# A change to a kernel

A Trainium2 kernel in raw Bass. Each change is traced through the code before it is run; then its result is given, and at the end why.

## The inputs

From the reference program:

~~~python
D_MODEL = 1024
BATCH = 1
SEQ = 256
DEPTH = 2
HEAD_DIM = 64
RET_DIM = D_MODEL // 4
RET_HEADS = RET_DIM // HEAD_DIM
RET_CHUNK = 128
SSD_DIM = D_MODEL // 2
SSD_HEADS = SSD_DIM // HEAD_DIM
SSD_GROUPS = 2
SSD_STATE = 64
SSD_CONV = 4
SSD_CHUNK = 128
SSD_CONV_DIM = SSD_DIM + 2 * SSD_GROUPS * SSD_STATE
SWA_DIM = D_MODEL // 4
SWA_HEADS = SWA_DIM // HEAD_DIM
SWA_KV_HEADS = 2
SWA_KV_DIM = SWA_KV_HEADS * HEAD_DIM
WINDOW = 128
REL_BUCKETS = 32
REL_MAX_DIST = WINDOW
MIX_DIM = RET_DIM + SSD_DIM + SWA_DIM
IN_SIZES = (RET_DIM, RET_DIM, RET_DIM, RET_DIM,
            SSD_DIM, SSD_CONV_DIM, SSD_HEADS,
            SWA_DIM, SWA_KV_DIM, SWA_KV_DIM)
IN_DIM = sum(IN_SIZES)
D_FF = 2816
N_EXPERTS = 8
TOP_K = 2
D_FF_EXPERT = 3584
N_DENSE = (DEPTH + 1) // 2
N_MOE = DEPTH // 2
DEEPNORM_ALPHA = (2 * DEPTH) ** 0.25
DEEPNORM_BETA = (8 * DEPTH) ** -0.25
LN_EPS = 1e-5
CHUNK = 64
N_MEM = 256
MLSTM_HEADS = 4
MLSTM_WIDTH = D_MODEL
QKV_BLOCK = 4
MLSTM_CONV = 4
def setup_inputs(seed=0):
    out = dict(first_inputs(seed))
    for name, value in second_inputs(seed + 1).items():
        if name != "x":
            out[name + "_2"] = value
    return out
def setup_inputs(seed=0):
    import zlib
    import numpy as np
    out = dict(_drawn_inputs(seed))
    spreads = {}
    factors = {'conv_b': 3.517,
     'ssd_norm_w': 2.783,
     'sinks': 7.304,
     'router_b': 4.965,
     'ml_conv_b_2': 3.308,
     'ml_norm_g_2': 6.043,
     'ml_skip_2': 8.0,
     'cv_ln_g_2': 4.883,
     'cv_ln_b_2': 5.718,
     'cv_b_pw_2': 3.518,
     'norm_x_2': 8.0,
     'norm_mem_2': 8.0,
     'norm_ffn_2': 2.706,
     'ffn_b_up_2': 2.691,
     'ffn_dw_b_2': 2.776,
     'final_norm_2': 2.786}
    for name, (base, spread) in spreads.items():
        noise = np.random.default_rng([zlib.crc32(name.encode()), seed]).standard_normal(out[name].shape)
        drawn = base * np.exp(spread * noise) if base else spread * noise
        out[name] = __import__('jax').numpy.asarray(drawn.astype(out[name].dtype))
    for name, factor in factors.items():
        out[name] = (out[name] * factor).astype(out[name].dtype)
    return out
~~~

## The kernel

This version passes the check below. Parts that the changes do not touch are left out, as marked.

~~~python
import math
import numpy as np
import concourse.bass as bass
from concourse import mybir
from contextlib import ExitStack
F32 = mybir.dt.float32
F32R = mybir.dt.float32r
I32 = mybir.dt.int32
ACT = mybir.ActivationFunctionType
ALU = mybir.AluOpType
AX = mybir.AxisListType.X
AP = bass.AP
D = 1024
S = 256
# ... lines 15 to 80 left out
N_PAIRS = 11
def downs(p):
    if p < N_PAIRS - 2:
        return (p - 1,) if p else ()
    return {N_PAIRS - 2: (), N_PAIRS - 1: (N_PAIRS - 3,), N_PAIRS: (N_PAIRS - 2, N_PAIRS - 1)}[p]
def u_ffn(wg, wu, wd, up0, key):
    out = []
    for p in range(N_PAIRS + 1):
        if p < N_PAIRS:
# ... lines 90 to 157 left out
def emit_program(nc, ctx, A, out):
# ... lines 159 to 177 left out
    PS = ctx.enter_context(nc.psum_tensor("PS", [128, 8, 512], F32))
# ... lines 179 to 215 left out
    par0, par, par_late = sig("par0", 16), sig("par", 16), sig("par_late", 16)
# ... lines 217 to 224 left out
    pe_ada, dve_ada = sig("pe_ada"), sig("dve_ada")
# ... lines 226 to 275 left out
    ring, slot_of, before, held = [0, 1], [], [], {}
# ... lines 277 to 305 left out
    def load(s, i):
        if before[i] is not None:
            s.wait_ge(*(used if before[i] in whole else lo)(before[i]))
        elif slot_of[i] in (2, 3):
            s.wait_ge(*dve_ada("step", ADA1 - 1))
            s.wait_ge(*pe_ada("sum", 2))
        elif slot_of[i] == NRAW + 4:
            s.wait_ge(*dve_ada("step", 7))
# ... lines 314 to 318 left out
    def split_hi(a):
        n = cursor["hi"]
        cursor["hi"] += 1
        if n < len(halved):
            i = halved[n]
            a.wait_ge(*raw[slot_of[i]](i))
            if n >= NH:
                a.wait_ge(*used(halved[n - NH]))
            a.activation(HI[:, n % NH, 0:size(i)], raw_at(i), ACT.Copy).then_inc(*hi.up(i))
    def split_lo(v):
        m = cursor["lo"]
        cursor["lo"] += 1
        if m < len(halved):
            i = halved[m]
            n = size(i)
            v.wait_ge(*hi(i))
            v.tensor_tensor(LO[:, m % NH, 0:n], raw_at(i), HI[:, m % NH, 0:n].bitcast(F32), ALU.subtract).then_inc(
                *lo.up(i))
# ... lines 337 to 516 left out
    def ada_load(s, m):
        l, b, k, c0, cols, sl, slot, acc, prev, _ = ADA[m]
        if prev is not None:
            s.wait_ge(*dve_ada("step", prev))
# ... lines 521 to 524 left out
    def ada_step(v, m):
# ... lines 526 to 528 left out
        if k == 0:
# ... lines 530 to 532 left out
            v.tensor_scalar(o, slot, pcol("c", 0), None, ALU.mult).then_inc(*dve_ada.up("step", m))
        else:
            v.wait_ge(*dve_ada("step", m - 1))
            v.scalar_tensor_tensor(o, slot, pcol("c", k), o, ALU.mult, ALU.add).then_inc(*dve_ada.up("step", m))
    def pe_ada_first(t, bank):
        acc = ADA[ADA_OF[0]][7]
        t.wait_ge(*dve_ada("step", ADA_OF[0]))
        for q in range(4):
            b = bank + q % 2
            if q > 1:
                t.wait_ge(*dve_ada("sum", 0, q - 2))
            turn(t, [(PS[:, b, 128 * j:128 * j + 128], acc[:, 512 * q + 128 * j:512 * q + 128 * j + 128])
                     for j in range(4)]).then_inc(*pe_ada.up("turn", 0, q))
    def dve_ada_first(v, bank):
        for q in range(4):
            v.wait_ge(*pe_ada("turn", 0, q))
            v.tensor_reduce(MOD[:, 0, 4 * q:4 * q + 4], PS[:, bank + q % 2, :].rearrange("p (a n) -> p a n", a=4), AX,
                            ALU.add).then_inc(*dve_ada.up("sum", 0, q))
        v.wait_ge(*dve_ada.last())
        v.tensor_tensor(MOD[:, 0, 0:16], MOD[:, 0, 0:16], pcols("b_ada0", 16, 0), ALU.add).then_inc(*dve_ada.up())
        v.wait_ge(*dve_ada.last())
        v.tensor_scalar(MOD[:, 0, 8:16], MOD[:, 0, 8:16], 1.0, None, ALU.add).then_inc(*dve_ada.up("mod", 0))
    def pe_ada_sum(t, n, bank):
        acc = ADA[ADA_OF[n]][7]
        t.wait_ge(*dve_ada("step", ADA_OF[n]))
# ... lines 558 to 560 left out
    def dve_ada_sum(v, n, bank):
        l, b = ADA[ADA_OF[n]][0:2]
        v.wait_ge(*pe_ada("sum", n))
        z = v.tensor_tensor(MOD[:, l, 16 * b:16 * b + 16], PS[:, bank, 0:16], pcols(f"b_ada{l}", 16, 16 * b), ALU.add)
        for q in (8, 16, 32, 40):
            if 16 * b <= q < 16 * b + 16:
                z.then_inc(*dve_ada.up())
                v.wait_ge(*dve_ada.last())
                z = v.tensor_scalar(MOD[:, l, q:q + 8], MOD[:, l, q:q + 8], 1.0, None, ALU.add)
        z.then_inc(*dve_ada.up("mod", n))
# ... lines 571 to 947 left out
    def act_mixer1(a, l):
# ... lines 949 to 973 left out
        if l == 0:
            a.wait_ge(*dve_ada("mod", 0))
# ... lines 976 to 1064 left out
    def dve_mixer1(v, l):
# ... lines 1066 to 1181 left out
        if l == 0:
            dve_ada_sum(v, 1, 3)
# ... lines 1184 to 1245 left out
            v.tensor_tensor(XS[:, k, :], PS[:, 4 + k, :], XS[:, k, :], ALU.add).then_inc(*dve_mix.up())
            v.wait_ge(*act_ev(f"in{l}r2", k))
            v.wait_ge(*dve_mix.last())
            v.tensor_tensor(XS[:, k, :], XS[:, k, :], SZ[:, k, :], ALU.mult).then_inc(*dve_mix.up("gated", l, k))
        split_lo(v)
        ada()
        v.wait_ge(*pool_rs("ssd", l))
        v.tensor_tensor(R[:, :, 256:768].rearrange("p t (g d) -> p t g d", g=2),
                        XS.rearrange("p t (g d) -> p t g d", g=2), view(m4, [2, 2], [1, 2], [0, 256]),
                        ALU.mult).then_inc(*dve_mix.up("ssd", l))
        dve_fm_scaled(v, ("mix", l), [2, 3, 0, 1], X2H, X2L, lambda c: pcol(f"ssd_norm{l}", c - 2) if 2 <= c < 6 else None,
                      MIXED)
        if l == 1:
            dve_combine(v, 1, 0)
            v.wait_ge(*dve_res("combined", 1, 0))
            dve_diag(v, "scale", HSC)
        split_lo(v)
        if l == 1:
            v.wait_ge(*pe_res("rows", "scale", 1))
            dve_diag(v, "shift", HSH)
        split_lo(v)
        if l == 1:
            v.wait_ge(*pe_res("rows", "shift", 1))
            dve_diag(v, "gate", MOD[:, 1, 40:48])
        split_lo(v)
        def last_sum():
            if l == 0:
                dve_ada_sum(v, 2, 1)
                v.wait_ge(*dve_ada("mod", 2))
                dve_combine(v, 0, 0)
        dve_residual(v, l, 0, f"out{l}", last_sum)
    RH3 = X2H[:, :, :].rearrange("p a b -> p (a b)").rearrange("p (s c n) -> p s c n", s=4, c=2)
    RL3 = X2L[:, :, :].rearrange("p a b -> p (a b)").rearrange("p (s c n) -> p s c n", s=4, c=2)
    SG = ar(6144, 2, 512)
    HF = ar(7168, 2, 512)
    PD = ar(4096, 2, 4, 258)
    CV = ar(6160, 2, 4, 256)
    def pe_ffn(t, key, tag, free_g, free_u, done, before_end):
        n = 0
        for p in range(N_PAIRS + 1):
            if p < N_PAIRS:
                for half, nm in ((0, "g"), (1, "u")):
                    i, b = CH[key + nm][p], (p % 2) * 2 + half
                    t.wait_ge(*lo(i))
                    if p > 1:
                        t.wait_ge(*(free_u(p - 2) if half else free_g(p - 2)))
                    if p + half == 0:
                        for q in range(4):
                            t.wait_ge(*dve_fm(tag, "lo", q))
                            mm_fm(t, i, b, X1H, X1L, 0, (2 * q, 2 * q + 1))
                    else:
                        mm_fm(t, i, b, X1H, X1L, 0, range(8))
                    mm_fm(t, i, b, X1H, X1L, 1, range(8)).then_inc(*used.up(i))
                    done(n, p)
                    n += 1
            for q in downs(p):
                i = CH[key + "d"][q]
                t.wait_ge(*lo(i))
                t.wait_ge(*dve_ffn(key, "lo", q))
                if q == N_PAIRS - 1:
                    before_end()
                mm_down(t, i, lambda c: RH3[:, q % 3, c, :], lambda c: RL3[:, q % 3, c, :], [4, 5, 6, 7], q == 0,
                        q == N_PAIRS - 1, key + "d").then_inc(*used.up(i))
                done(n, p)
                n += 1
    def act_hidden(a, key, p, src):
        a.wait_ge(*dve_ffn(key, "hid", p))
        if p > 2:
            a.wait_ge(*used(CH[key + "d"][p - 3]))
        a.activation(RH3[:, p % 3].rearrange("p c n -> p (c n)"), src, ACT.Copy).then_inc(*act_ffn.up(key, "hi", p))
    def dve_hidden(v, key, p, src):
        v.wait_ge(*act_ffn(key, "hi", p))
        v.tensor_tensor(RL3[:, p % 3].rearrange("p c n -> p (c n)"), src,
                        RH3[:, p % 3].rearrange("p c n -> p (c n)").bitcast(F32), ALU.subtract).then_inc(
            *dve_ffn.up(key, "lo", p))
    def ada_of(n):
        return ADA1 + n - (n > 8) - (n > 17) - (n > 26)
    def pe_ffn1(t):
        def done(n, p):
            if n in (9, 18, 28):
# ... lines 1326 to 1331 stand in the diff
        pe_to_fm(t, ("f", 0), X, [2, 3], lambda nb: dve_res("z", 0, 0, nb))
        pe_ffn(t, "ffn", ("f", 0), lambda p: act_ffn("ffn", "silu", p) if p not in (2, 5) else dve_ada("mod", 3 + p // 3),
               lambda p: dve_ffn("ffn", "hid", p), done, before_end)
    def act_ffn1(a):
        a.wait_ge(*dve_res("combined", 0, 0))
        act_fm_biased(a, ("f", 0), [2, 3], ACT.Identity, lambda c: HSC[:, c:c + 1], lambda c: HSH[:, c:c + 1])
        split_hi(a)
        for p in range(N_PAIRS):
            split_hi(a)
            split_hi(a)
            a.wait_ge(*used(CH["ffng"][p]))
            if p > 1:
                a.wait_ge(*dve_ffn("ffn", "hid", p - 2))
            a.activation(SG[:, p % 2, :], PS[:, (p % 2) * 2, :], ACT.Silu).then_inc(*act_ffn.up("ffn", "silu", p))
# ... lines 1346 to 1361 stand in the diff
            v.wait_ge(*act_ffn("ffn", "silu", p))
            v.wait_ge(*used(CH["ffnu"][p]))
            v.tensor_tensor(HF[:, p % 2, :], SG[:, p % 2, :], PS[:, (p % 2) * 2 + 1, :], ALU.mult).then_inc(
                *dve_ffn.up("ffn", "hid", p))
            dve_hidden(v, "ffn", p, HF[:, p % 2, :])
        dve_fm_biased(v, ("f", 0), X1H, X1L)
        split_lo(v)
# ... lines 1369 to 1383 stand in the diff
    m1, den2, CNT = ar(8272, 2), ar(8274, 2), ar(8280, 8)
    PP, PG, PGT = ar(8448, 2, 2, 128), ar(8960, 2, 2, 128), ar(9472, 2, 256)
    SGm, HFm = ar(9984, 2, 512), ar(11008, 2, 512)
    YE = ar(12032, 2, 1024)
    GB2, LG2, LB2 = ar(14080, 1024), ar(15104, 1024), CST[:, C_DEC:C_DEC + 1024]
    CMP, CM2 = ar(9984, 2, 8, 8), ar(10112, 2, 8, 8)
    SCR, SHR = ar(12032, 1024), ar(13056, 1024)
    GH = X1H[:, :, :].rearrange("p a b -> p (a b)").rearrange("p (s c n) -> p s c n", s=2, c=8)
    GL = X1L[:, :, :].rearrange("p a b -> p (a b)").rearrange("p (s c n) -> p s c n", s=2, c=8)
    RHm = X2H[:, :, :].rearrange("p a b -> p (a b)").rearrange("p (s c n) -> p s c n", s=4, c=4)
    RLm = X2L[:, :, :].rearrange("p a b -> p (a b)").rearrange("p (s c n) -> p s c n", s=4, c=4)
    def pe_router(t):
        t.wait_ge(*act_res("rows", "gate", 1))
        for cp in range(4):
            if cp % 2 == 0:
                t.wait_ge(*dve_res("z", 1, 0, cp // 2))
            turn(t, [(PS[:, cp, 256 * ci + 128 * tt:256 * ci + 128 * tt + 128],
                      X[:, tt, 128 * (2 * cp + ci):128 * (2 * cp + ci) + 128])
                     for ci in range(2) for tt in range(2)]).then_inc(*pe_moe.up("xf", cp))
        t.wait_ge(*act_moe("xf", 3))
        t.wait_ge(*misc.all())
        for k in range(2):
            for c in range(8):
                z = t.matmul(PS[:, 0, 8 * k:8 * k + 8], XF[:, c, 128 * k:128 * k + 128], WR[:, c, :], start=(c == 0),
                             stop=(c == 7))
        z.then_inc(*pe_moe.up("logits"))
        t.wait_ge(*dve_moe("picked"))
        t.matmul(PS[:, 1, 0:8], tri, RK[:, 0, :], start=True, stop=True)
        t.matmul(PS[:, 1, 8:16], ones, RK[:, 0, :], start=True, stop=False)
        t.matmul(PS[:, 1, 8:16], tri, RK[:, 1, :], start=False, stop=True)
        t.matmul(PS[:, 1, 16:24], ones, RK[:, 0, :], start=True, stop=False)
        t.matmul(PS[:, 1, 16:24], ones, RK[:, 1, :], start=False, stop=True).then_inc(*pe_moe.up("ranked"))
    def act_router(a):
        a.wait_ge(*dve_res("combined", 1, 0))
        for cp in range(4):
            a.wait_ge(*pe_moe("xf", cp))
            for ci in range(2):
                c = 2 * cp + ci
                z = a.activation(XF[:, c, :], PS[:, cp, 256 * ci:256 * ci + 256], ACT.Identity, bias=HSH[:, c:c + 1],
                                 scale=HSC[:, c:c + 1])
            z.then_inc(*act_moe.up("xf", cp))
        a.wait_ge(*dve_moe("shifted"))
        a.activation(GG, GG, ACT.Exp).then_inc(*act_moe.up("exp"))
    def dve_router(v):
        v.wait_ge(*act_res("rows", "shift", 1))
        v.wait_ge(*dve_res("z", 1, 0, 1))
        for k in range(2):
            z = v.tensor_tensor(HM[:, k, :], X[:, k, :], SCR, ALU.mult)
        z.then_inc(*dve_moe.up())
        v.wait_ge(*dve_moe.last())
        for k in range(2):
            z = v.tensor_tensor(HM[:, k, :], HM[:, k, :], SHR, ALU.add)
        z.then_inc(*dve_moe.up("hm"))
        for cp in (1, 3):
            v.wait_ge(*pe_moe("xf", cp))
        dve_gains(v, 1, 0, 0)
        v.wait_ge(*pe_moe("logits"))
        v.tensor_tensor(LGT, PS[:, 0, 0:16].rearrange("p (k n) -> p k n", k=2), view(rbias, [0, 2], [1, 8]),
                        ALU.add).then_inc(*dve_moe.up())
        v.wait_ge(*dve_moe.last())
        mine, other = view(LGT, [8, 2], [1, 8], [0, 8]), view(LGT, [8, 2], [0, 8], [1, 8])
        low = view(CST[:, C_LOW:C_LOW + 64], [0, 2], [8, 8], [1, 8])
        v.tensor_tensor(CMP, other, mine, ALU.is_gt)
        v.tensor_tensor(CM2, other, mine, ALU.is_equal).then_inc(*dve_moe.up())
        v.wait_ge(*dve_moe.last())
        v.tensor_tensor(CM2, CM2, low, ALU.mult).then_inc(*dve_moe.up())
        v.wait_ge(*dve_moe.last())
        v.tensor_tensor(CMP, CMP, CM2, ALU.add).then_inc(*dve_moe.up())
        v.wait_ge(*dve_moe.last())
        v.tensor_reduce(RK, CMP, AX, ALU.add).then_inc(*dve_moe.up())
        v.wait_ge(*dve_moe.last())
        v.tensor_scalar(RK, RK, 1.5, None, ALU.is_lt).then_inc(*dve_moe.up("picked"))
        v.tensor_reduce(m1, LGT, AX, ALU.max).then_inc(*dve_moe.up())
        v.wait_ge(*dve_moe.last())
        v.tensor_tensor(GG, LGT, view(m1, [1, 2], [0, 8]), ALU.subtract).then_inc(*dve_moe.up("shifted"))
        dve_gains(v, 1, 0, 1)
        v.wait_ge(*act_moe("exp"))
        v.tensor_tensor(GG, GG, RK, ALU.mult).then_inc(*dve_moe.up())
        v.wait_ge(*dve_moe.last())
        v.tensor_reduce(den2, GG, AX, ALU.add).then_inc(*dve_moe.up())
# ... lines 1464 to 2088 left out
    def act_layer2(a, l):
# ... lines 2090 to 2175 left out
        split_hi(a)
        a.wait_ge(*pe_two("den", l))
        a.activation(DN[:, 0:8], PS[:, 2, 0:8], ACT.Abs).then_inc(*act_two.up("den", l))
        ev_bias(f"in2{l}z", 3, SZ2, ACT.Silu, f"b_in{l}", 8)
        split_hi(a)
        for c in range(8):
            z = a.activation(XC[:, c, :], XC[:, c, :], ACT.Copy, scale=pcol(f"ml_skip{l}", c))
        z.then_inc(*act_two.up("skip", l))
        for j in range(2):
            ev_bias(f"in2{l}s", j, GS, ACT.Sigmoid, f"b_in{l}", 32)
            split_hi(a)
        if l == 0:
            act_squares(a, MEM, lambda k, ns: MSQ[:, k, ns], lambda q: mem_in(l, 1), "mem")
        ev_bias(f"in2{l}s", 2, GS, ACT.Sigmoid, f"b_in{l}", 32)
        split_hi(a)
        act_to_fm(a, ("ht", l), X2H, XC)
        ev_bias(f"in2{l}s", 3, GS, ACT.Sigmoid, f"b_in{l}", 32)
        split_hi(a)
        for cp in range(4):
            a.wait_ge(*pe_fm(("mem", l), cp))
            for ci in range(2):
                c = 2 * cp + ci
                z = a.activation(MF[:, c, :], fm_bank([4, 5, 6, 7], cp, ci), ACT.Copy, scale=pcol(f"norm_mem{l}", c))
            z.then_inc(*act_fm.up(("mem", l), cp))
        for j in range(4):
            ev_copy(f"mld{l}", j, YM, places[f"mld{l}", j][0])
            if j == 0:
                split_hi(a)
        def ev_ut(cp):
            a.wait_ge(*pe_two("ut", cp, l))
            a.activation(UT[:, :, 256 * cp:256 * cp + 256], PS[:, 2 + cp % 2, :].rearrange("p (t n) -> p t n", t=2),
                         ACT.Copy).then_inc(*act_two.up("ut", cp, l))
        for j in range(4):
            ev_copy(f"xk{l}", j, KT, places[f"xk{l}", j][0])
        a.wait_ge(*dve_two("ymgate", 3, l))
        for cp in range(4):
            ev_ut(cp)
        act_fm_biased(a, ("ut", l), [2, 3], ACT.Silu, lambda c: pcol(f"cv_ln_g{l}", c), lambda c: pcol(f"cv_ln_b{l}", c), UC)
        for _ in range(3):
            split_hi(a)
        a.wait_ge(*used(CH[f"xv{l}"][3]))
        for q in range(4):
            z = a.activation(VM[:, q // 2, 512 * (q % 2):512 * (q % 2) + 512], PS[:, 4 + q, :], ACT.Copy)
        z.then_inc(*act_two.up("vm", l))
        for j in range(4):
            ev_bias(f"in2{l}t", j, GT, ACT.Sigmoid, f"b_in{l}", 40)
            split_hi(a)
        for j in range(4):
            ev_bias(f"cvp{l}", j, YC, ACT.Identity, f"cv_b_pw{l}", 0)
            a.wait_ge(*dve_two("merged", j, l))
            a.activation(X1H[:, 2 * j:2 * j + 2, :], YM[:, 2 * j:2 * j + 2, :], ACT.Copy).then_inc(
                *act_two.up("merged", j, l))
            split_hi(a)
        for _ in range(3):
            split_hi(a)
        act_squares(a, X, xn, lambda q: dve_two("outx", q, l), "x", l)
        act_fm_scaled(a, ("nx", l), [4, 5, 6, 7], X1H, lambda c: pcol(f"norm_x{l}", c))
        split_hi(a)
        for j in range(4):
            ev_copy(f"xq{l}", j, QTx, j % 2)
            split_hi(a)
        for h in range(4):
            a.wait_ge(*dve_two("xmax", h, l))
            for k in range(2):
                z = a.activation(P4[:, h, 256 * k:256 * k + 256], PS[:, 4 + h, 256 * k:256 * k + 256], ACT.Exp,
                                 bias=ngx[:, 2 * h + k:2 * h + k + 1], scale=0.0625,
                                 accum_out=denx[:, 2 * h + k:2 * h + k + 1])
            z.then_inc(*act_two.up("xexp", h, l))
        for h in range(4):
            a.wait_ge(*pe_two("xpt", h, l))
            a.activation(PTx[:, h, :], PS[:, 2 + h % 2, :], ACT.Copy).then_inc(*act_two.up("xpt", h, l))
        for h in range(4):
            a.wait_ge(*pe_two("xo", h, l))
            a.activation(X2H[:, 2 * h:2 * h + 2, :], PS[:, 4 + h, :].rearrange("p (c n) -> p c n", c=2),
                         ACT.Copy).then_inc(*act_two.up("xo", h, l))
        for _ in range(3):
            split_hi(a)
        act_squares(a, X, xn, lambda q: dve_two("attx", q, l), "ffn", l)
        act_fm_scaled(a, ("nf", l), [4, 5, 6, 7], X1H, lambda c: pcol(f"norm_ffn{l}", c))
        split_hi(a)
# ... lines 2256 to 2264 stand in the diff
                    a.wait_ge(*dve_ffn(key, "conv", p - 2, q))
                for ci in range(2):
# ... lines 2267 to 2281 stand in the diff
            for c, k in taps[:n]:
                v.wait_ge(*(dve_two("tap", c, k - 1, l) if k > 1 else act_two("tap", c // 2, l)))
                v.scalar_tensor_tensor(UC[:, c, :], UP[:, c, k:k + 256], pcol(f"cv_dw_w{l}", 8 * k + c), UC[:, c, :],
                                       ALU.mult, ALU.add).then_inc(*dve_two.up("tap", c, k, l))
            del taps[:n]
        def build(j):
            v.tensor_tensor(view(bd[j], [128, 8], [4, 32], [1, 4]), view(WB[:, 3 * l + j, :], [4, 8], [0, 32], [1, 4]),
                            view(CST[:, C_BD:C_BD + 32], [0, 8], [1, 32], [0, 4]), ALU.mult).then_inc(
                *dve_two.up("bd", j, l))
        def conv4(j):
            v.wait_ge(*act_two("tap4", j, l))
            for k in range(1, 4):
                for c in (2 * j, 2 * j + 1):
                    z = v.scalar_tensor_tensor(XC[:, c, :], XM[:, c, k:k + 256], pcol(f"ml_conv_w{l}", 8 * k + c),
                                               XC[:, c, :], ALU.mult, ALU.add)
                if k < 3:
                    z.then_inc(*dve_two.up())
                    v.wait_ge(*dve_two.last())
            z.then_inc(*dve_two.up("conv4", j, l))
        def glu(j):
            v.wait_ge(*act_ev(f"in2{l}g", j))
            v.tensor_tensor(UP[:, 2 * j:2 * j + 2, 30:286], UP[:, 2 * j:2 * j + 2, 30:286],
                            SGT[:, 2 * (j % 2):2 * (j % 2) + 2, :], ALU.mult).then_inc(*dve_two.up("glu", j, l))
        dve_rms(v, X, XN, "mix", l)
        dve_fm_scaled(v, ("n1", l), [4, 5, 6, 7], X1H, X1L, lambda c: pcol(f"norm_mix{l}", c))
        split_lo(v)
        v.wait_ge(*small_in.all())
        build(2)
        if l == 0:
            split_lo(v)
        build(0)
        build(1)
        for j in range(4):
            conv4(j)
            split_lo(v)
        split_lo(v)
        glu(0)
        split_lo(v)
        conv_taps(20)
        split_lo(v)
        glu(1)
        conv_taps(11)
        split_lo(v)
        conv_taps(11)
        split_lo(v)
        conv_taps(11)
        glu(2)
        split_lo(v)
        conv_taps(12)
        split_lo(v)
        conv_taps(11)
        glu(3)
        split_lo(v)
        conv_taps(25)
        v.wait_ge(*pe_two("gates", 1, 7, l))
        v.tensor_tensor(halves(GA), PS[:, 6:8, 0:8], view(mbg[:, l, :], [0, 2], [1, 8]),
                        ALU.add).then_inc(*dve_two.up("gatesum", l))
        v.wait_ge(*dve_two.last())
        dve_softplus(v, act_two, dve_two, SPF, GA, -1.0, soft, "soft", l,
                     between=(lambda: conv_taps(5), lambda: conv_taps(3)))
        conv_taps(19)
        v.wait_ge(*pe_two("cumsum", l))
        v.tensor_copy(CSF, PS[:, 2, 0:16]).then_inc(*dve_two.up())
        v.wait_ge(*dve_two.last())
        v.tensor_tensor(gates4(Gc), halves(GA)[:, :, 0:4], halves(CSF)[:, :, 4:8], ALU.add).then_inc(*dve_two.up("g", l))
        conv_taps(3)
        split_lo(v)
        v.wait_ge(*pe_two("grow", l))
        v.tensor_copy(GR, PS[0:4, 3, 0:256]).then_inc(*dve_two.up())
        v.wait_ge(*dve_two.last())
        v.tensor_tensor_scan(MR, GR, GR, 0.0, ALU.max, ALU.max).then_inc(*dve_two.up("maxrow", l))
        conv_taps(4)
        v.wait_ge(*pe_two("maxcol", l))
        v.tensor_tensor(gates4(NM), halves(CSF)[:, :, 4:8], PS[:, 2, 16:24].rearrange("p (t h) -> p t h", t=2),
                        ALU.subtract).then_inc(*dve_two.up("norm", l))
        def logs(h):
            b, o = 3 - h // 2, 256 * (h % 2)
            v.wait_ge(*pe_two("maxall", h | 1, l))
            v.scalar_tensor_tensor(EE[:, h, 0:256], negm, Gc[:, h:h + 1], PS[:, b, o:o + 256], ALU.add, ALU.subtract)
            v.scalar_tensor_tensor(EE[:, h, 256:384], negm[:, 0:128], Gc[:, 4 + h:5 + h], PS[:, b, o + 128:o + 256], ALU.add,
# ... lines 2362 to 2437 left out
        conv_taps(10)
        gate_ym(2)
        conv_taps(10)
        gate_ym(3)
        conv_taps(240)
        def ut_stats(i):
            v.wait_ge(*act_two("ut", 2 * i + 1, l))
            for k in range(2):
                z = v.bn_stats(STT[:, k, 6 * i:6 * i + 6], UT[:, k, 512 * i:512 * i + 512])
            return z
        ut_stats(0)
        ut_stats(1).then_inc(*dve_two.up())
        v.wait_ge(*dve_two.last())
        for k in range(2):
            z = v.bn_aggr(MV[:, k, :], STT[:, k, 0:12])
        z.then_inc(*dve_two.up("utvar", 1, l))
        v.wait_ge(*pool_rs("ut", l))
        for k in range(2):
            z = v.tensor_scalar(UT[:, k, :], UT[:, k, :], MV[:, k, 0:1], RS[:, k:k + 1], ALU.subtract, ALU.mult)
        z.then_inc(*dve_two.up("utn", l))
        dve_fm_biased(v, ("ut", l), X2H, X2L, UC)
        for _ in range(7):
            split_lo(v)
        for j in range(4):
            o, ym = YC[:, 2 * j:2 * j + 2, :], YM[:, 2 * j:2 * j + 2, :]
            v.wait_ge(*act_ev(f"in2{l}t", 3))
            v.wait_ge(*act_ev(f"cvp{l}", j))
            v.tensor_tensor(o, o, GT[:, 2 * j:2 * j + 2, :], ALU.mult).then_inc(*dve_two.up())
            v.wait_ge(*dve_two.last())
            v.tensor_tensor(ym, ym, o, ALU.add).then_inc(*dve_two.up("merged", j, l))
            v.wait_ge(*act_two("merged", j, l))
            v.tensor_tensor(X1L[:, 2 * j:2 * j + 2, :], ym, X1H[:, 2 * j:2 * j + 2, :].bitcast(F32),
                            ALU.subtract).then_inc(*dve_two.up("mergedlo", j, l))
            split_lo(v)
        def add_x(key, name):
            for q in range(4):
                xs = X[:, q // 2, 512 * (q % 2):512 * (q % 2) + 512]
                v.wait_ge(*bank_done(key, q))
                v.tensor_tensor(xs, xs, PS[:, 4 + q, :], ALU.add).then_inc(*dve_two.up(name, q, l))
        for _ in range(3):
            split_lo(v)
        add_x(f"out2{l}", "outx")
        dve_rms(v, X, XN, "x", l)
        dve_fm_scaled(v, ("nx", l), [4, 5, 6, 7], X1H, X1L, lambda c: pcol(f"norm_x{l}", c))
        split_lo(v)
        for _ in range(4):
            split_lo(v)
        def highest(h):
            v.wait_ge(*pe_two("xs", h, l))
            v.tensor_reduce(mxx[:, 2 * h:2 * h + 2], PS[:, 4 + h, :].rearrange("p (k n) -> p k n", k=2), AX,
                            ALU.max).then_inc(*dve_two.up())
            v.wait_ge(*dve_two.last())
            v.tensor_scalar(ngx[:, 2 * h:2 * h + 2], mxx[:, 2 * h:2 * h + 2], -0.0625, None, ALU.mult).then_inc(
                *dve_two.up("xmax", h, l))
        def shares(h):
            v.wait_ge(*act_two("xexp", h, l))
            v.reciprocal(denx[:, 2 * h:2 * h + 2], denx[:, 2 * h:2 * h + 2]).then_inc(*dve_two.up())
            v.wait_ge(*dve_two.last())
            for k in range(2):
                pv = P4[:, h, 256 * k:256 * k + 256]
                z = v.tensor_scalar(pv, pv, denx[:, 2 * h + k:2 * h + k + 1], None, ALU.mult)
            z.then_inc(*dve_two.up("xp", h, l))
        highest(0)
        highest(1)
        shares(0)
        highest(2)
        shares(1)
        highest(3)
        shares(2)
        shares(3)
        for h in range(4):
            v.wait_ge(*act_two("xo", h, l))
            v.tensor_tensor(X2L[:, 2 * h:2 * h + 2, :], PS[:, 4 + h, :].rearrange("p (c n) -> p c n", c=2),
                            X2H[:, 2 * h:2 * h + 2, :].bitcast(F32), ALU.subtract).then_inc(*dve_two.up("xolo", h, l))
        for _ in range(3):
            split_lo(v)
        add_x(f"xo{l}", "attx")
        dve_rms(v, X, XN, "ffn", l)
        dve_fm_scaled(v, ("nf", l), [4, 5, 6, 7], X1H, X1L, lambda c: pcol(f"norm_ffn{l}", c))
        split_lo(v)
# ... lines 2518 to 2526 stand in the diff
                    c = 22 * q + 2 * p + ci
                    s_, dst = PD[:, p % 2, 2 * q + ci, :], CV[:, p % 2, 2 * q + ci, :]
                    v.tensor_scalar(dst, s_[:, 0:256], pcol(f"ffn_dw_w{l}", c), pcol(f"ffn_dw_b{l}", c), ALU.mult,
                                    ALU.add).then_inc(*dve_ffn.up())
                    v.wait_ge(*dve_ffn.last())
                    v.scalar_tensor_tensor(dst, s_[:, 1:257], pcol(f"ffn_dw_w{l}", 44 + c), dst, ALU.mult,
                                           ALU.add).then_inc(*dve_ffn.up())
# ... lines 2534 to 2548 stand in the diff
            for nb in range(2):
                ns = slice(512 * nb, 512 * nb + 512)
                a.wait_ge(*dve_two("ffnx", 2 * k + nb, 1))
                z = a.activation(XN[:, k, ns], X[:, k, ns], ACT.Square, scale=1.0 / 32,
                                 accum_out=SQ[:, 2 * k + nb:2 * k + nb + 1])
            z.then_inc(*act_two.up("square", "final", k))
    def pool_final(g):
        for k in range(2):
            g.wait_ge(*act_two("square", "final", k))
            g.tensor_tensor(RS[:, k:k + 1], SQ[:, 2 * k:2 * k + 1], SQ[:, 2 * k + 1:2 * k + 2], ALU.add).then_inc(
                *pool_rs.up())
            g.wait_ge(*pool_rs.last())
            pool_rsqrt(g, RS[:, k:k + 1], RS[:, k:k + 1], RMS_EPS, "rms", "final", k)
    def dve_final(v):
        v.wait_ge(*fin_in.all())
        for k in range(2):
            v.wait_ge(*pool_rs("rms", "final", k))
            for nb in range(2):
                ns = slice(512 * nb, 512 * nb + 512)
                v.scalar_tensor_tensor(XN[:, k, ns], X[:, k, ns], RS[:, k:k + 1], FN[:, ns], ALU.mult,
                                       ALU.mult).then_inc(*dve_two.up("done", k, nb))
    def tensor_program(t):
        pe_front_program(t)
        pe_mixer1(t, 0)
        pe_ffn1(t)
        pe_late_params(t, 2)
        t.wait_ge(*act_front("late", 2))
        pe_mixer1(t, 1)
        pe_moe_program(t)
    def tensor_program2(t):
        pe_last_scatter(t)
        for l in range(2):
            pe_layer2(t, l)
    def scalar_program(a):
        act_front_program(a)
        act_mixer1(a, 0)
        act_ffn1(a)
        act_mixer1(a, 1)
        act_moe_program(a)
    def scalar_program2(a):
        for l in range(2):
            act_layer2(a, l)
        act_final(a)
    def vector_program(v):
        dve_front_program(v)
        dve_mixer1(v, 0)
        dve_ffn1(v)
        dve_mixer1(v, 1)
        dve_moe_program(v)
    def vector_program2(v):
        dve_last_norm(v)
        for l in range(2):
            dve_layer2(v, l)
        dve_final(v)
    def pool_residual(g, l, j):
        g.wait_ge(*dve_res("var", l, j))
        pool_rsqrt(g, RS, MV[:, :, 1], LN_EPS, "res", l, j)
    def gpsimd_program(g):
        g.memset(MHALF, -0.5).then_inc(*pool_rs.up("minus_half"))
        g.wait_ge(*pool_rs.last())
        pool_rotary(g)
        for l in range(2):
            g.wait_ge(*dve_fm(("h", l), "lo", 3))
            g.memset(XP[:, :, 0:3], 0.0).then_inc(*pool_mix.up("pad", l))
            g.wait_ge(*dve_mix("retvar", l))
            pool_rsqrt(g, v8, v8, LN_EPS, "ret", l)
            g.wait_ge(*act_mix("ssdvar", l))
            pool_rsqrt(g, m4, m4, LN_EPS, "ssd", l)
            pool_residual(g, l, 0)
            if l == 0:
                pool_residual(g, 0, 1)
    def gpsimd_program2(g):
        pool_last_norm(g)
        for l in range(2):
            pool_rms(g, "mix", l)
            g.wait_ge(*dve_fm(("n1", l), "lo", 3))
            g.memset(UP[:, :, 0:30], 0.0)
            g.memset(XM[:, :, 0:3], 0.0).then_inc(*pool_two.up("xmpad", l))
            g.wait_ge(*dve_two("hvar", l))
            pool_rsqrt(g, R8s, view(MV8[:, 1:2], [2, 8]), LN_EPS, "heads", l)
# ... lines 2629 to 2671 left out
    def sync_program2(s):
# ... lines 2673 to 2675 left out
        for k in range(2):
            s.wait_ge(*dve_two("done", k, 1))
# ... lines 2678 to 2744 left out
~~~

## The check

Each version is built for the chip and then run in the instruction-level simulator with its race detector on. The run must end, and the outputs must be finite and agree with the reference within bounds. A version can fail by a data race, a semaphore race, a deadlock, NaN or inf, wrong values, a read of memory that it has not written, or a refusal by the build. The simulator fills memory that was never written with NaN and refuses most reads of bytes that still belong to an earlier tile. The race detector takes semaphore waits and drains, with what follows from them, as order. Queue order serves between TensorE's matmuls and transposes, except in the row-tile case below; on another engine it does not order a compute instruction's write after an earlier compute instruction's read, whatever the distance. It also counts as data races, when nothing orders them, two engines on one PSUM bank and 32-partition quadrant, reads included; two matmuls from different row tiles of one tiling mode into one bank and quadrant; and two Pool instructions in which different Q7 cores both read or both write the same 16 partitions, the cores being counted from each operand's start partition. A wait on an engine's compute instruction covers its earlier compute instructions. Most reads of SBUF or PSUM bytes last written under another tensor's name are refused, padding included.

## Change 1, to the kernel above

~~~diff
--- before.py
+++ after.py
@@ -1326,6 +1326,7 @@
                 t.wait_ge(*dve_ffn("ffn", "hid", p - 1))
                 pe_ada_sum(t, 2 + n // 9, 2 * ((p + 1) % 2))
         def before_end():
+            t.wait_ge(*dve_ada("mod", 5))
             pe_late_params(t, 0)
             pe_late_params(t, 1)
             pe_rows(t, (0, 1))
@@ -1346,16 +1347,17 @@
             act_hidden(a, "ffn", p, HF[:, p % 2, :])
             if 3 <= p < 10:
                 act_late_params(a, p - 3)
-            if p > 0:
+            if 0 < p < N_PAIRS - 2:
                 split_hi(a)
+        split_hi(a)
+        split_hi(a)
         act_residual(a, 0, 1)
         act_late_columns(a)
     def dve_ffn1(v):
         def done(n, p):
-            if n in (10, 19, 30):
+            if n in (10, 19):
                 dve_ada_sum(v, 2 + n // 9, 2 * ((p + 1) % 2))
-            if n < 32:
-                split_lo(v)
+            split_lo(v)
             if n < 27 and n not in (8, 17, 26):
                 ada_step(v, ada_of(n))
         def hidden(p):
@@ -1369,15 +1371,22 @@
         done(0, 0)
         done(1, 0)
         hidden(0)
-        for p in range(1, N_PAIRS):
+        for p in range(1, N_PAIRS - 1):
             done(3 * p - 1, p)
             done(3 * p, p)
             hidden(p)
-            done(3 * p + 1, p)
+            if p < N_PAIRS - 2:
+                done(3 * p + 1, p)
             if p in (1, 2):
                 dve_gains(v, 0, 0, p - 1)
+        split_lo(v)
+        split_lo(v)
+        hidden(N_PAIRS - 1)
+        dve_ada_sum(v, 5, 2)
         dve_diag(v, (0, 1), MOD[:, 0, 40:48])
         dve_combine(v, 0, 1)
+        split_lo(v)
+        split_lo(v)
         dve_residual(v, 0, 1, "ffnd", lambda: None)
     HM = ar(6144, 2, 1024)
     RK, RP, RP2, GG, LGT = [ar(8192 + 16 * i, 2, 8) for i in range(5)]
@@ -2256,9 +2265,6 @@
         key = f"ff2{l}"
         a.wait_ge(*pool_two("ffnpad", l))
         for p in range(N_PAIRS):
-            split_hi(a)
-            if p < N_PAIRS - 1:
-                split_hi(a)
             for q, nm in ((0, "g"), (1, "u")):
                 a.wait_ge(*used(CH[key + nm][p]))
                 if p > 1:
@@ -2267,15 +2273,16 @@
                     z = a.activation(PD[:, p % 2, 2 * q + ci, 2:258], PS[:, (p % 2) * 2 + q, 256 * ci:256 * ci + 256],
                                      ACT.Identity, bias=pcol(f"ffn_b_up{l}", 22 * q + 2 * p + ci))
                 z.then_inc(*act_ffn.up(key, "pad", p, q))
+                split_hi(a)
                 if q == 0:
-                    if p == N_PAIRS - 1:
-                        split_hi(a)
                     a.wait_ge(*dve_ffn(key, "conv", p, 0))
                     a.activation(CV[:, p % 2, 0:2, :], CV[:, p % 2, 0:2, :], ACT.Silu).then_inc(
                         *act_ffn.up(key, "silu", p))
             act_hidden(a, key, p, CV[:, p % 2, 2:4, :].rearrange("p c n -> p (c n)"))
-            if p > 0:
+            if 0 < p < N_PAIRS - 2:
                 split_hi(a)
+        split_hi(a)
+        split_hi(a)
     def dve_layer2(v, l):
         taps = [(c + i, k) for c in (0, 2, 4, 6) for k in range(1, 31) for i in range(2)]
         def conv_taps(n):
@@ -2518,9 +2525,6 @@
         key = f"ff2{l}"
         v.wait_ge(*pool_two("ffnpad", l))
         for p in range(N_PAIRS):
-            split_lo(v)
-            if p < N_PAIRS - 1:
-                split_lo(v)
             for q in range(2):
                 v.wait_ge(*act_ffn(key, "pad", p, q))
                 for ci in range(2):
@@ -2534,15 +2538,18 @@
                     v.wait_ge(*dve_ffn.last())
                     z = v.scalar_tensor_tensor(dst, s_[:, 2:258], pcol(f"ffn_dw_w{l}", 88 + c), dst, ALU.mult, ALU.add)
                 z.then_inc(*dve_ffn.up(key, "conv", p, q))
-                if q == 0 and p == N_PAIRS - 1:
+                if q == 0:
                     split_lo(v)
             hv = CV[:, p % 2, 2:4, :]
             v.wait_ge(*dve_ffn(key, "conv", p, 1))
             v.wait_ge(*act_ffn(key, "silu", p))
             v.tensor_tensor(hv, hv, CV[:, p % 2, 0:2, :], ALU.mult).then_inc(*dve_ffn.up(key, "hid", p))
             dve_hidden(v, key, p, hv.rearrange("p c n -> p (c n)"))
-            if p > 0:
+            split_lo(v)
+            if 0 < p < N_PAIRS - 2:
                 split_lo(v)
+        split_lo(v)
+        split_lo(v)
         add_x(key + "d", "ffnx")
     def act_final(a):
         for k in range(2):
~~~

### Trace

1. The diff, hunk by hunk.
- `before_end` gains `t.wait_ge(*dve_ada("mod", 5))` on TensorE.
- `act_ffn1`: the `split_hi` after `act_hidden` runs for p = 1..8 only, and two follow the loop.
- `dve_ffn1.done`: n = 30 no longer triggers `dve_ada_sum`, and the guard `n < 32` goes.
- `dve_ffn1` tail: p = 10 is peeled. Two `split_lo`, `hidden(10)`, `dve_ada_sum(v, 5, 2)`, diag, combine, two `split_lo`, residual.
- `act_layer2`: splits move from ahead of the pair to one after each half's `pad`, with two at the end.
- `dve_layer2`: the same, with one after the q = 0 conv, one after `dve_hidden`, one more for p = 1..8, and two at the end.
- Memory touched: HI and LO rings, PS bank 2, MOD[:, 1, 32:48].

2. TensorE chunk order. `downs` gives () for 0, (p-1,) for 1..8, () for 9, (8,) for 10 and (9, 10) for 11. With n counted, g0=0, u0=1. For p = 1..8, g=3p-1, u=3p, d(p-1)=3p+1. Then g9=26, u9=27, g10=28, u10=29, d8=30, d9=31, d10=32. That is 33 chunks.

3. Split counts in ffn1. ACT before: 1 + 22 + 10 = 33; after: 1 + 22 + 8 + 2 = 33. DVE before: 1 + 32 (n = 0..31) = 33. After: 1, n = 0, 1, three each for p = 1..8 (24) and n = 26, 27 for p = 9, giving 29; then 2 and 2 give 33. The cursors leave the function where they did before, so later chunks keep their pairing.

4. Is any `ada_step` lost? It needs n < 27 and n not in (8, 17, 26), so the last is n = 25, in p = 8. p = 9 still calls `done(26)` and `done(27)`. No step is lost, and the removed `done(28..31)` calls held only splits and the sum.

5. Sum banks. TensorE at n = 9 (p = 3) uses 2*((3+1)%2) = 0, at n = 18 (p = 6) bank 2, at n = 28 (p = 10) bank 2, with sum index 2 + 28//9 = 5. DVE n = 10 (p = 3) reads bank 0 and n = 19 (p = 6) bank 2. The new literal `dve_ada_sum(v, 5, 2)` reads bank 2 with index 5. Matching.

6. Does anything overwrite bank 2 before the later read? g10 and u10 use banks 0 and 1, and down products banks 4 to 7. `before_end` calls `pe_late_params` and `pe_rows`, whose banks are left out. Formerly `dve_ffn(key, "lo", 10)` covered the sum, because the sum stood ahead of `hidden(10)`. Now it does not, but the added wait on `("mod", 5)` does. The read of PS is the first instruction in `dve_ada_sum`, and the "mod" increment sits on the final instruction after it, so the wait covers the read.

7. Can that new wait deadlock? TensorE reaches it after g10, `pe_ada_sum` 5, u10, d8 and d9. DVE needs `pe_ada("sum", 5)` and `used(ffnu[10])`, both issued earlier on TensorE, plus `act_ffn hi 10`. `hidden(10)` itself needs silu 10, which needs g10. None needs `before_end`.

8. Lateness of the splits in ffn1. Let L ≥ 0 be how many FFN chunks were split before entry. The 31 DVE splits before `hidden(10)` reach index L+30, so lo of u10 (29) and d8 (30) is available. d9 and d10 may need the last two splits, which stand after combine. At L = 0 TensorE would stop at `lo(d9)` until combine is through. Would `dve_diag` or `dve_combine` wait for something TensorE does only in `before_end`? Their bodies are left out. The mixer shows the sequence combine, diag, and only then `pe_res("rows", ...)` before the next diag, so in the printed use rows come after diag. The printed lines show no such return wait; the point stays a small uncertainty, and it disappears if L is at least 2.

9. Upper side. A `split_hi` of ring number n waits `used(halved[n - NH])`. The two final ACT splits have relative indices L+31 and L+32, and the old 33rd had L+32 as well, already after `act_hidden(10)`. The moved one waits no newer chunk. On DVE, the last two wait for `hi`, which ACT issues before `act_residual`; ACT does not need DVE's combine for them. If L = NH the last waits d10, which needs diag and mod 5, both now ahead on DVE. Closed for this order.

10. Buffers. A later `split_lo` writes LO only after `hi(i)`, which itself follows `used` of the slot's old chunk, so no move can make the write early. RAW slot reloads wait `lo` of the former chunk and follow the delay.

11. MOD. Sum 5 writes MOD[:, 1, 32:48]. The next printed reader is `dve_diag(v, (0, 1), MOD[:, 0, 40:48])`, layer 0, whose sum 2 was waited on in the mixer. Whether combine(0, 1) reads layer 1 columns 32..47 is unseen; combine(0, 0) followed sums 1 and 2, which fits the layer 0 range 24..39, so combine(0, 1) should take layer 1 columns 0..15. That is sum 3, old and waited through. The later diag of MOD[:, 1, 40:48] comes long after, behind waits on later DVE instructions. The Trainium skill's VectorE page warns that same-engine read-after-write needs such a wait.

12. Second FFN counts. ACT before the change: 2 per pair (22) plus 10 = 32. After: 22 + 8 + 2 = 32. DVE after: 11 + 11 + 8 + 2 = 32, before 22 + 10. One split precedes the loop in both, giving 33.

13. Does a pair wait on a chunk not yet split? Splits before the wait at q = 0: p = 0 has 1 (needs g0, index 0); p = 1 has 3 (g1, index 2); p = 5 has 15 (g5, 14); p = 9 has 27 (g9, 26); p = 10 has 29 (g10, 28). Before q = 1 there is one more: p = 0 has 2 (u0, 1), p = 5 has 16 (u5, 15), p = 10 has 30 (u10, 29). Enough even at L = 0, on both ACT and DVE. d(p-1), index 3p+1, is ready by the end of pair p. At p = 9, `act_hidden` waits only d6, and at p = 10 d7 (25). After the loop 33 are split, so d8, d9, d10 run before `add_x`.

14. Crossed waits in that loop. ACT's q = 0 split follows `pad(p, 0)` and precedes silu; DVE's follows conv 0. DVE's q = 0 split needs the hi just issued by ACT. DVE's first end split needs ACT's q = 1 split, which stands before `act_hidden`; the second needs the one after it. For the ring, ACT's q = 0 split waits at most index 3p (u_p) if L ≤ NH, and u_p needs only the release of pair p-2. The q = 1 split waits at most d(p-1), whose `lo` DVE issued in pair p-1 (at L = NH and p = 9, in pair 9). The third waits at most g(p+1), which needs pair p-1 released. No cycle.

15. Weighing. Counts, banks and orders agree. The riskiest new access is the late DVE read of bank 2 against `pe_late_params`, closed by `t.wait_ge(*dve_ada("mod", 5))`. The unseen bodies of combine and diag leave a small deadlock chance. The forecast is that the version should pass.

Verdict before the run: it passes the check (chance of passing: 85 in 100).

### Result

The version passed the check. It also gave the right result on a Trainium2 chip.

## Why change 1 passed

A near version failed with a data race:

~~~text
PsumBankConflict: PSUM bank conflict (core 0): PE WRITE(PS) and the earlier DVE READ(PS) both use PSUM bank 2, partitions 0-31, and nothing orders them: the earlier instruction is DVE instruction #321 and engine PE is only synchronized with DVE instructions through #320.
Prior Instruction I-3702 : DVE TensorTensor wait:S[pe_ada]>=9 out=[dt.float32@MOD_set+80:[[96, 128], [1, 16]]] in=[dt.float32@PS_set+1024:[[4096, 128], [1, 16]], dt.float32@PC_set+88:[[1536, 128], [1, 16]]] op=AluOpType.add  update:S[dve_ada]++1
[cut]
~~~

From that version to this one:

~~~diff
--- before.py
+++ after.py
@@ -1327,4 +1327,5 @@
                 pe_ada_sum(t, 2 + n // 9, 2 * ((p + 1) % 2))
         def before_end():
+            t.wait_ge(*dve_ada("mod", 5))
             pe_late_params(t, 0)
             pe_late_params(t, 1)
~~~

The easiest place to break is PSUM bank 2 at the end of the first FFN. `dve_ada_sum(v, 5, 2)` stands after `hidden(N_PAIRS - 1)`, so TensorE's `t.wait_ge(*dve_ffn(key, "lo", q))` with q = 10 covers DVE only up to an instruction before that read. `before_end` then writes PSUM again.

The near version lacks only `t.wait_ge(*dve_ada("mod", 5))`, and its message fits. The DVE read waits `S[pe_ada]>=9`: four turns and sums 1 to 5. It reads `PS_set+1024`, which is bank 2, and writes `MOD_set+80`, which is `MOD[:, 1, 32:48]`. That is sum 5. TensorE was ordered only through #320, and the read is #321. The message does not name the writing call; `pe_late_params` is likely.

The PS read comes first in `dve_ada_sum` and the "mod" increment sits on its last instruction, so the wait covers the read. It cannot close a cycle, since `pe_ada_sum` for 5 and u10 are already issued on TensorE.

The rule is the check's: two engines on one bank and quadrant need an order. The PSUM page says such an overlap raises a hardware error. The near version on a chip is not run.

Each FFN still makes 33 splits, counting the one before its loop.

The trace in hindsight. Step 6 decided it, with step 7 closing the deadlock side of the same wait.

Step 14 is false in two places at p = 0, both taken at L = NH. "The q = 1 split waits at most d(p-1)" fails at p = 0: that split has index L+2, so it waits index 2, which is g1, and no d(-1) exists. "At most index 3p (u_p)" fails at p = 0: the index is 1, which is u0, and 3p is 0. Neither makes a cycle.

Steps 8 and 11 rested on the left-out bodies of `dve_combine` and `dve_diag`, and step 6 on those of `pe_late_params` and `pe_rows`. The pass settles step 8's deadlock doubt, and finds no harmful MOD read as feared in step 11.

To carry over. When a PSUM read is moved past the instruction whose semaphore another engine used to cover it, look for a new wait on the read's own later increment before that engine's next write to the bank, and check that the reader needs nothing from behind that wait.
